# A change to a kernel

A Trainium2 kernel in raw Bass. Each change is traced through the code before it is run; then its result is given, and at the end why.

## The inputs

From the reference program:

~~~python
D_MODEL = 1024
BATCH = 1
SEQ = 256
DEPTH = 1
GRID_W = 64
N_META = 16
EPS = 1e-6
NA_HEADS = 8
NA_HEAD_DIM = 64
NA_WIDTH = NA_HEADS * NA_HEAD_DIM
NA_WIN_H = 8
NA_WIN_W = 16
HG_HEADS = 4
HG_DK = 128
HG_DV = 128
HG_KDIM = HG_HEADS * HG_DK
HG_VDIM = HG_HEADS * HG_DV
HG_CHUNK = 16
D_FF = 4 * D_MODEL
IN_SPLIT = (NA_WIDTH, NA_WIDTH, NA_WIDTH,
            HG_KDIM, HG_KDIM, HG_KDIM, HG_VDIM, HG_VDIM,
            D_MODEL, D_MODEL)
IN_COLS = sum(IN_SPLIT)
DEPTH_2 = 2
CHUNK = 64
POOL_WINDOWS = (2, 4, 8, 16)
POOL_GROUP = D_MODEL // 4
POOL_WIDTH = 4 * POOL_GROUP
SGU_LEN = 128
SGU_HEAD_DIM = 128
SGU_WIDTH = D_MODEL
SGU_HEADS = SGU_WIDTH // SGU_HEAD_DIM
GLA_HEADS = 4
GLA_KW = D_MODEL // 2
GLA_VW = D_MODEL
GLA_DK = GLA_KW // GLA_HEADS
GLA_DV = GLA_VW // GLA_HEADS
GLA_RANK = 16
GLA_TAU = 16.0
SB_HEAD_DIM = 128
SB_WIDTH = D_MODEL
SB_HEADS = SB_WIDTH // SB_HEAD_DIM
SB_QBLOCK = 128
EVEN_IN = sum(EVEN_SIZES)
ODD_IN = sum(ODD_SIZES)
N_ODD = DEPTH_2 // 2
def setup_inputs(seed=0):
    out = dict(first_inputs(seed))
    for name, value in second_inputs(seed + 1).items():
        if name != "x":
            out[name + "_2"] = value
    return out
def setup_inputs(seed=0):
    import zlib
    import numpy as np
    out = dict(_drawn_inputs(seed))
    spreads = {}
    factors = {'hg_norm': 3.026,
     'na_rpb': 6.484,
     'hg_lb_logits': 3.232,
     'pool_scale_2': 4.539,
     'sgu_norm_g_2': 8.0,
     'sgu_b_2': 3.517,
     'gla_gate_b_2': 7.006,
     'gla_norm_g_2': 8.0}
    for name, (base, spread) in spreads.items():
        noise = np.random.default_rng([zlib.crc32(name.encode()), seed]).standard_normal(out[name].shape)
        drawn = base * np.exp(spread * noise) if base else spread * noise
        out[name] = __import__('jax').numpy.asarray(drawn.astype(out[name].dtype))
    for name, factor in factors.items():
        out[name] = (out[name] * factor).astype(out[name].dtype)
    return out
~~~

## The kernel

This version passes the check below. Parts that the changes do not touch are left out, as marked.

~~~python
from contextlib import ExitStack
import numpy as np
import concourse.bass as bass
from concourse import mybir
F32 = mybir.dt.float32
F32R = mybir.dt.float32r
U8 = mybir.dt.uint8
ALU = mybir.AluOpType
ACT = mybir.ActivationFunctionType
AX = mybir.AxisListType
EPS = 1e-6
NRAW = 6
# ... lines 13 to 17 left out
PCOLS = {}
# ... lines 19 to 23 left out
CCOLS = {}
# ... lines 25 to 32 left out
def plan():
# ... lines 34 to 57 left out
    first = len(out)
# ... lines 59 to 103 left out
class Counts:
    def __init__(self, sem):
        self.sem, self.sems, self.n, self.last, self.value, self.by = sem, {}, {}, {}, {}, {}
# ... lines 107 to 109 left out
    def of(self, name):
        name = SHARE.get(name, name)
        if name not in self.sems:
            self.sems[name] = self.sem("s_" + name)
# ... lines 114 to 134 left out
class Engine:
    def __init__(self, real):
        self.real, self.reached = real, {}
    def wait_ge(self, sem, value):
        if self.reached.get(sem.name, 0) < value:
            self.reached[sem.name] = value
            self.real.wait_ge(sem, value)
    def dma_start(self, *a, **k):
        return self.real.dma_start(*a, **k)
# ... lines 144 to 241 left out
def build(nc, ws, par, cst, msk, xt, xk, biasd, negwd, late, bsd, wtd, crd, out):
# ... lines 243 to 246 left out
    with ExitStack() as ctx:
        def sbt(stack, name, shape, dt=F32):
            return stack.enter_context(nc.sbuf_tensor(name, shape, dt))
        def sem(name):
            return ctx.enter_context(nc.semaphore(name))
        c = Counts(sem)
# ... lines 253 to 279 left out
        crow = sbt(ctx, "crow", [128, 1024])
        anew, gw = crow[:, 0:512], crow[:, 512:768]
# ... lines 282 to 297 left out
        bias = sbt(pna, "bias", [128, 8, 416])
        negw = sbt(pna, "negw", [128, 416])
        rsK = sbt(pna, "rsK", [128, 288])
        phk = ExitStack()
        hK = sbt(phk, "hK", [128, 8, 272])
# ... lines 303 to 345 left out
        shc = sbt(ph2, "shc", [128, 9])
        nfs = sbt(ph2, "nfs", [128, 8])
        pml = ExitStack()
        u2 = [sbt(pml, f"u2{i}", [128, 256]) for i in range(3)]
        rs2 = sbt(pml, "rs2", [128, 256])
        pml.close()
        ph3 = ExitStack()
        aP = sbt(ph3, "aP", [128, 8, 272])
        s1 = sbt(ph3, "s1", [128, 2, 272])
        s2 = sbt(ph3, "s2", [128, 2, 272])
        pf = [sbt(ph3, f"pf{i}", [128, 2, 256]) for i in range(2)]
        ga = sbt(ph3, "ga", [128, 8, 256])
        gb = sbt(ph3, "gb", [128, 8, 256])
        vp = sbt(ph3, "vp", [128, 32])
        vn = sbt(ph3, "vn", [128, 2, 1024])
        wT = sbt(ph3, "wT", [128, 8, 128])
        bS = sbt(ph3, "bS", [128, 8, 128])
        ss = sbt(ph3, "ss", [128, 2, 8])
        uT = aP
        ph3.close()
        pho = ExitStack()
        gc = sbt(pho, "gc", [128, 8, 256])
        gd = sbt(pho, "gd", [128, 8, 256])
        go2 = flat(gd).rearrange("p (b k n) -> p b k n", b=2, k=8)
        pgl = ExitStack()
        gq = sbt(pgl, "gq", [128, 4, 256])
        gk = sbt(pgl, "gk", [128, 4, 256])
        gv = sbt(pgl, "gv", [128, 2, 1024])
        KI = sbt(pgl, "KI", [128, 4, 256])
        K2 = sbt(pgl, "K2", [128, 4, 128])
        K3 = sbt(pgl, "K3", [128, 4, 128])
        At = [sbt(pgl, f"At{i}", [128, 384]) for i in range(2)]
        glr = sbt(pgl, "glr", [128, 256])
        A1 = sbt(pgl, "A1", [128, 4, 256])
        A2 = sbt(pgl, "A2", [128, 4, 256])
        A3 = sbt(pgl, "A3", [128, 4, 256])
        dl = sbt(pgl, "dl", [128, 4, 4])
        oG = [flat(z[:, 2 * i:2 * i + 2, :]) for z in (A2, A3) for i in range(2)]
        pgl.close()
        psb = ExitStack()
        kqv = [[sbt(psb, f"{n}{i}", [128, 2, 256]) for n in ("sq_", "sk_", "sv_")] for i in range(3)]
        zs = [sbt(psb, f"zs{i}", [128, 384]) for i in range(3)]
        sl = [sbt(psb, f"sl{i}", [128, 384]) for i in range(3)]
        neg = sbt(psb, "neg", [128, 256], F32R)
        sbt(psb, "slpad", [128, 48])
        slp = [[sbt(psb, f"sl{n}{i}", [128, 384], F32R) for n in "hl"] for i in range(2)]
        psb.close()
        pho.close()
        ph2.close()
        banks = [ctx.enter_context(nc.psum_tensor(f"bank{i}", [128, 512], F32)) for i in range(8)]
        bank_of = {}
        def bk(*key):
            return banks[bank_of[key]] if c.known or key in bank_of else banks[0]
        AT_ONCE = ("mlp", "even", "fin", "odd")
        ALONE = ("k", "oo2", "zf", "a", "qk", "glr")
        def tile(label, t, n=256):
            if label in ALONE:
                return bk(label, t)[:, 0:n]
            return bk(label.rstrip("0123") if label[:4] == "down" else label, t // 2)[
                :, 256 * (t % 2):256 * (t % 2) + 256]
        def par_(name, i=0, n=1):
            a = PCOLS[name][0]
            return P[:, a + i:a + i + n]
        def pars(name):
            return par_(name, 0, PCOLS[name][1])
        def cst_(name, n=None):
            a, w = CCOLS[name]
            return C[:, a:a + (n or w)]
        def lbc(which, d, j):
            i = {"fa": 0, "fb": 3, "kc": 4, "nkc": 5}[which]
            return lbw[:, i, 4 * d + j:4 * d + j + 1]
        def wide(x, g):
            return x[:, 2 * g:2 * g + 2, :]
        raw_sem = [sem(f"raw{i}") for i in range(NRAW)]
        x_sem = [sem(f"l_x{i}") for i in range(4)]
        one = {n: sem("l_" + n) for n in ("cst", "par", "crow", "bias", "negw", "h", "msk", "wT", "bS", "late", "w0", "out")}
        def landed(i):
            return raw_sem[i % NRAW], 16 * (i // NRAW + 1)
        even0, odd0 = unit_of["even_in", 0, 0], unit_of["odd_in", 0, 0]
        def low_at(j):
            return at("low", j)
        def slot(i):
            return raw[:, i % NRAW, :]
        def streams(j):
            _, name, _, _, col, _ = items[mats[j]]
            return any(name == n and c0 <= col < c1 for n, c0, c1 in (
                ("w_in", 1024, 1536), ("w_in", 3072, 3584), ("even_in", 2048, 3072), ("odd_in", 1024, 2048),
                ("odd_in", 4112, 5136)))
        def half(j):
            n = j % NSPLIT
            o = 32 if n % 2 != streams(j) else 0
            return wh[:, n, o:o + 1024], wl[:, n, o:o + 1024]
        def last_unit(name, k0, c):
            return "unit", unit_of[name, k0, c]
        xa_end = {"x2": last_unit("w_in", 4, 5888), ("up", 1): last_unit("w_o", 4, 768),
                  ("up", 3): last_unit("w_down", 12, 768), "even": last_unit("w_down", 28, 768),
                  "odd": last_unit("even_in", 4, 4864)}
        H3 = "p (h c) -> p h c"
        def last_of(v, b, i):
            x = v[:, :, i:i + 1]
            return bass.AP(x.tensor, x.offset, [list(x.ap[0]), list(x.ap[1]), [0, b]])
        def halves(a, b):
            v = a.rearrange("p h (g two b) -> p (h g) two b", two=2, b=b)
            return v[:, :, 0, :], v[:, :, 1, :]
        def four(x):
            return x[:, :, :].rearrange("p h (c t) -> p (h c) t", t=64)
        def scores(b, hh):
            v = AT[:, 2 * hh:2 * hh + 2, :].rearrange("p h (a c) -> p h a c", c=128)
            return v[:, :, 1:3, :] if b == 128 else v[:, :, 0::3, :]
        HALVES = ((0, 128), (128, 256))
        MADE = {"even": {3: (0, 1), 4: (2,), 5: (3, 4), 6: (5,), 7: (6, 7)},
                "odd": {3: (0, 1), 4: (2, 3), 5: (4,), 6: (5,), 7: (6,), 8: (7,)}}
        LEFT = {"even": {4: 0, 6: 1, 8: 2, 10: 3}, "odd": {5: 0, 7: 1, 9: 2, 11: 3}}
        LEVELS = (0, 1, 2, 4, 8, 16, 32, 64, 128, 256)
        b_end = {("up", 0): last_unit("w_hg_out", 0, 768), ("up", 2): last_unit("w_down", 4, 768),
                 "ya0": last_unit("w_down", 20, 768), ("xu", "even"): last_unit("w_up", 4, 3840),
                 "p": last_unit("even_in", 4, 768), "yb0": last_unit("pool_w", 4, 0),
                 ("xu", "odd"): last_unit("even_out", 4, 768), "ya1": last_unit("odd_in", 4, 768),
                 "yb1": last_unit("even_out", 12, 768)}
        u_end = {0: b_end["up", 0], 1: xa_end["up", 1], 2: b_end["up", 2], 3: xa_end["up", 3]}
        def u_parts(g):
            return (B0, XA)[g % 2]
# ... lines 468 to 478 stand in the diff
                if i == 4:
                    e.dma_start(C[:, :], cst).then_inc(one["cst"], 16)
                if i == mats[even0 + AHEAD] + NRAW:
                    e.wait_ge(*at("x2_low", 7))
                    e.wait_ge(*at("x2_high", 7))
                    e.dma_start(wT[:, :, :], wtd).then_inc(one["wT"], 16)
                    e.dma_start(bS[:, :, :], bsd).then_inc(one["bS"], 16)
                if i >= NRAW:
                    if items[i - NRAW][0] == "m":
                        e.wait_ge(*low_at(mats.index(i - NRAW)))
                    else:
                        e.wait_ge(*at("ada", i - NRAW))
                        if i - NRAW == last_ada:
                            e.dma_start(crow[:, :], late).then_inc(one["late"], 16)
                e.dma_start(slot(i), ws[i]).then_inc(raw_sem[i % NRAW], 16)
            for g in range(4):
                e.wait_ge(*at("out", g))
                b, k = g // 2, 4 * (g % 2)
                e.dma_start(out[:, b, k:k + 4, :], go2[:, b, k:k + 4, :]).then_inc(one["out"], 16)
            e.wait_ge(one["out"], 64)
        def tensor_program(e):
            c.start("pe")
            sums = []
            def between():
                for f in sums:
                    f()
            w = Walk(unit_of, nothing, between)
            class Banks:
                def __init__(self, base):
                    self.base, self.freed, self.i = base, [()] * 4, 0
                def take(self, *key):
                    while self.freed[self.i % 4] is None:
                        self.i += 1
                    n = self.i % 4
                    self.i += 1
                    for event in self.freed[n]:
                        e.wait_ge(*at(*event))
                    self.freed[n] = None
                    bank_of[key] = self.base + n
                    return banks[self.base + n]
                def give(self, key, *events):
                    self.freed[bank_of[key] - self.base] = events
            main, side = Banks(0), Banks(4)
            def three(dst, a, b, first, last, low_first):
                for n, (i, j) in enumerate([(1, 0), (0, 0), (0, 1)] if low_first else [(0, 1), (0, 0), (1, 0)]):
                    m = e.matmul(dst, a[i], b[j], start=first and n == 0, stop=last and n == 2)
                return m
            def three_wide(dst, a, b, first, last):
                width = dst.shape[1]
                for n, (i, j) in enumerate([(0, 1), (0, 0), (1, 0)]):
                    for c in range(0, width, 256):
                        m = e.matmul(dst[:, c:c + 256], a[i], b[j][:, c:c + 256], start=first and n == 0 and c == 0,
                                     stop=last and n == 2 and c + 256 == width)
                return m
            def two_wide(dst, a, b, first, last):
                width = dst.shape[1]
                for n in range(2):
                    for c in range(0, width, 256):
                        m = e.matmul(dst[:, c:c + 256], a, b[n][:, c:c + 256], start=first and n == 0 and c == 0,
                                     stop=last and n == 1 and c + 256 == width)
                return m
            def t_tiles(label, name, c0, c1, X, ready, freed, k0=0, nk=8, n0=0, n1=256, width=256, xk=0, t0=0,
                        ring_of=lambda t: main):
                if label not in ALONE:
                    t_pairs(label, name, c0, c1, X, ready, freed, main, k0, t0, None, nk, n0, xk)
                    return
                def start(tiles):
                    for t in tiles:
                        ring_of(t).take(label, t)
                def unit(j, q, kn, tiles):
                    if j == 0:
                        e.wait_ge(*at("first_low", 0))
# ... lines 551 to 556 left out
                    for k, b, t in todo:
                        if j == 0 and k == 2 and b == 0:
                            e.wait_ge(*low_at(j))
                        for event in ready(xk + q + k):
# ... lines 561 to 563 left out
                        m = three(bk(label, t)[:, 0:n1 - n0], (hi[:, k, s], lo[:, k, s]),
                                  (X[0][:, xk + q + k, n0:n1], X[1][:, xk + q + k, n0:n1]),
# ... lines 566 to 573 left out
            def first(label, name, X, site):
                t_tiles(label, name, 0, 1024, X, unnormed(site), lambda t: [(label + "_scaled", t)], n1=258,
                        ring_of=lambda t: side if t in (4, 5) else main)
            def t_pairs(label, name, c0, c1, X, ready, freed, ring, k0=0, t0=0, group=None, nk=8, n0=0, xk=0):
# ... lines 578 to 583 left out
                def unit(j, q, kn, tiles):
                    e.wait_ge(*low_at(j))
                    hi, lo = (x.rearrange("p (k n) -> p k n", n=256) for x in half(j))
                    for k in range(4):
                        for event in ready(xk + q + k):
                            e.wait_ge(*at(*event))
                        for b, t in enumerate(tiles):
                            s = slice(128 * b, 128 * b + 128)
                            m = three(of(tile(label, t)), (hi[:, k, s], lo[:, k, s]),
                                      (cols(X[0][:, xk + q + k, :]), cols(X[1][:, xk + q + k, :])),
# ... lines 594 to 626 left out
            def square_sum(site, k, *freed):
# ... lines 628 to 630 left out
                e.wait_ge(one["cst"], 16)
# ... lines 632 to 650 left out
            X, XM = XA, (XAh, XAl)
            units = []
            def mean_squares():
                units.append(0)
                if len(units) == 3:
# ... lines 656 to 658 left out
                    e.wait_ge(one["cst"], 16)
# ... lines 660 to 668 left out
            def attention():
                for s in range(10):
# ... lines 671 to 684 left out
                    if 1 <= s <= 8:
                        S, ps = sP[(s - 1) % 3], side.take("turn", s - 1)
                        e.wait_ge(*at("prob", s - 1))
                        e.wait_ge(one["cst"], 16)
# ... lines 689 to 799 left out
            t_tiles("hg", "w_hg_out", 0, 1024, (B0h, B0l),
                    lambda k: [("hg_high", k - 4), ("hg_low", k - 4)], lambda t: [("hg_mix", t)], nk=4, xk=4)
# ... lines 802 to 818 left out
            first("a", "even_in", F1, "even")
# ... lines 820 to 844 left out
            def sgu():
                for hh in range(8):
                    ps = side.take("sgu", hh)
                    e.wait_ge(*at("vn_norm", 1))
                    e.wait_ge(*at("wT", 0))
                    for b in range(2):
                        m = e.matmul(ps[:, 128 * b:128 * b + 128], vn[:, b, 128 * hh:128 * hh + 128], wT[:, hh, :],
# ... lines 852 to 871 left out
            def odd_first():
                for step in range(1, 12):
                    if step == 6:
                        ps = [side.take("lr", g) for g in range(2)]
                        e.wait_ge(*at("glr", 0))
                        e.wait_ge(one["late"], 16)
# ... lines 878 to 951 left out
            first("qk", "odd_in", F0, "odd")
# ... lines 953 to 1020 left out
        def scalar_program(e):
# ... lines 1022 to 1028 left out
            def feed_for(j):
                for i, u, it in feed.until(j + 1 + LEAD):
                    if it[0] == "m":
# ... lines 1032 to 1034 left out
                        if u == 0:
                            e.copy(half(u)[0][:, 512:1024], slot(i)[:, 512:1024]).then_inc(*up("high", u))
                        else:
                            e.copy(half(u)[0], slot(i)).then_inc(*up("high", u))
            w = Walk(unit_of, feed_for, nothing)
            class Ring:
                def __init__(self, n):
                    self.freed, self.i = [()] * n, 0
                def take(self):
                    while self.freed[self.i % len(self.freed)] is None:
                        self.i += 1
                    n = self.i % len(self.freed)
                    self.i += 1
                    for event in self.freed[n]:
                        e.wait_ge(*at(*event))
                    self.freed[n] = None
                    return n
                def give(self, n, *events):
                    self.freed[n] = events
            squares, thr = Ring(4), Ring(2)
            def tiles(label, name, c0, c1, leave, **k):
                w.tiles(label, name, c0, c1, nothing, nothing, leave, **k)
            def tanh_of(label, t, ps, event):
                n = thr.take()
                e.wait_ge(*at("mm", (label, t)))
                e.activation(th[n][:, 0:ps.shape[1]], ps, ACT.Tanh, scale=0.5).then_inc(*up("tanh", event))
                th_at[event] = n
                return n
            def silu(label):
                def leave(ts):
                    for t in ts:
                        n = tanh_of(label, t, tile(label, t), (label, t))
                        thr.give(n, ("silu", (label, t)))
                return leave
            def to(label, dst, name, event, scale=None, n=256):
                def leave(ts):
                    for t in ts:
                        e.wait_ge(*at("mm", (label, t)))
                        if scale is None:
                            e.copy(dst(t), tile(label, t, n)).then_inc(*up(name, event(t)))
                        else:
                            e.mul(dst(t), tile(label, t, n), scale(t)).then_inc(*up(name, event(t)))
                return leave
            def square(site, k, event, scale=1.0):
                n = squares.take()
                e.wait_ge(*at(*event))
                e.activation(sq[n][:, 0:256], h[:, k, 16:272], ACT.Square, scale=scale).then_inc(*up("sq", (site, k)))
                sq_at[site, k] = n
                if k == 0:
                    return
                if k < 6 or site in AT_ONCE:
                    squares.give(n, ("sq_add", (site, k)))
                else:
                    squares.give(n, ("sums", (site, k)))
                if k == 7:
                    squares.give(sq_at[site, 0], ("sums", (site, 7 if site in AT_ONCE else 5)))
            def rsqrt(site, ps, N, after, rs=rsB):
                e.wait_ge(*at(*after))
                e.activation(lnb[:, 0:N], ps, ACT.Ln, bias=EPS, scale=1.0 / 1024).then_inc(*up("ln", site))
                e.wait_ge(*now("ln"))
                e.activation(rs[:, 0:N], lnb[:, 0:N], ACT.Exp, scale=-0.5).then_inc(*up("rs", site))
            def unnormed_high(site, dst, k, event, scale):
                e.wait_ge(*at(*event))
                e.activation(dst[:, k, 0:256], h[:, k, 16:272], ACT.Identity, scale=scale).then_inc(
                    *up("xu_high", (site, k)))
            def shift_high(dst, layer):
                e.copy(dst[:, :, 256:258], bc(adaT[:, layer, 0:8], [[1, 8], [0, 2]])).then_inc(
                    *up("shift_high", layer))
            def shifted_high(site, layer, k):
                e.wait_ge(*at("xn", (site, k)))
                e.wait_ge(*at("mm", xa_end[site]))
                e.activation(XAh[:, k, 16:272], va[k % 3], ACT.Identity, bias=adaT[:, layer, k:k + 1]).then_inc(
                    *up("xa_high", (site, k)))
            def shifted(label, t, dst, name):
                e.wait_ge(*at(label + "_scaled", t))
                e.activation(dst, dst, ACT.Identity, bias=shc[:, t:t + 1]).then_inc(*up(name, t))
# ... lines 1111 to 1117 stand in the diff
                    e.wait_ge(one["w0"], 16)
                    e.copy(half(0)[0][:, 0:512], slot(0)[:, 0:512]).then_inc(*up("first_high", 0))
                if k in (1, 5):
                    feed_for(k // 4 - LEAD)
            for k in range(8):
                e.activation((vt[k // 2 % 3] if k % 2 else sq[k // 2])[:, :], hK[:, k, :], ACT.Square).then_inc(
                    *up("sq", ("mix", k)))
                if k in (1, 5):
                    feed_for(2 + k // 4 - LEAD)
                if k == 5:
                    e.wait_ge(*at("sq_pair", 0))
            feed_for(0)
            rsqrt("mix", bk("sums", "mix")[:, 0:272], 272, ("sums", ("mix", 7)), rsK)
            e.dma_start(h[:, :, :], xt).then_inc(one["h"], 16)
            e.dma_start(bias[:, :, :], biasd).then_inc(one["bias"], 16)
            e.dma_start(negw[:, :], negwd).then_inc(one["negw"], 16)
            def scaled():
                for _ in range(8):
                    yield
                for k in range(8):
                    e.wait_ge(*at("xn", ("mix", k)))
                    e.copy(XAh[:, k, 0:272], vt_of("mix", k)[:, :]).then_inc(*up("xa_high", ("mix", k)))
                    if k % 2:
                        yield
            scaling = scaled()
            w.side.append(scaling)
            tiles("k", "w_in", 512, 1024, nothing)
            tiles("q", "w_in", 0, 512, nothing)
            table(EXP_SET)
            for i in (1, 2):
                e.wait_ge(*at("lb", ("diff", i)))
                e.activation(lbw[:, i, :], lbw[:, i, :], ACT.Exp).then_inc(*up("par", ("lb", i)))
            def attention():
                for s in range(10):
                    if s < 8:
                        S, nm = sP[s % 3], nmr[s % 3]
                        e.wait_ge(*at("most", s))
                        for b in range(2):
                            e.activation(S[:, 208 * b:208 * b + 208], S[:, 208 * b:208 * b + 208], ACT.Exp,
                                         bias=nm[:, b:b + 1], accum_out=nm[:, 2 + b:3 + b]).then_inc(
                                             *up("exp", (s, b)))
                        yield
                    if 1 <= s <= 8:
                        hh = s - 1
                        ps = bk("turn", hh)
                        e.wait_ge(*at("turn", hh))
                        if hh >= 3:
                            e.wait_ge(*at("pv", (hh - 3) // 2))
                        e.copy(PT[hh % 3][:, :], ps[:, 0:256])
                        e.copy(PTm[hh % 3][:, :], ps[0:112, 256:512]).then_inc(*up("turned", hh))
                        yield
                    if s >= 2:
                        if s % 2:
                            p = s // 2 - 1
                            e.wait_ge(*at("pv", p))
                            e.copy(by_eights(B0h[:, p, :]), eights(bk("pv", p)[:, 0:256])).then_inc(*up("na_high", p))
                        yield
            def v_out(col):
                for b in range(3):
                    e.wait_ge(*at("mm", ("v", 0, b)))
                    n = 112 if b == 2 else 128
                    e.mul(vM[:, :] if b == 2 else vN[:, b, :], bk("v", 0, b)[0:n, :], rcol[0:n, 2 * b:2 * b + 1]).then_inc(
                        *up("v", (0, b)))
            def meta_rows(label, N, M):
                def leave(col):
                    for b in range(3):
                        d, n = (M[:, :], 32) if b == 0 else (N[:, b - 1, :], 128)
                        e.wait_ge(*at("mm", (label, col, b)))
                        e.copy(d, bk(label, col, b)[0:n, :]).then_inc(*up(label, (col, b)))
                return leave
            def rows(label, name, c0, c1, leave):
                w.rows(label, name, c0, c1, nothing, nothing, leave)
            w.side[:] = [in_turn(scaling, attention())]
            w.steps = 2
            e.dma_start(crow[:, :], crd).then_inc(one["crow"], 16)
# ... lines 1193 to 1206 left out
            e.dma_start(m32, msk).then_inc(one["msk"], 16)
            e.wait_ge(one["crow"], 16)
            e.activation(flat(gna[:, 0:4, :]), crow[:, :], ACT.Tanh, scale=0.5).then_inc(*up("par", "c"))
            def recurrence():
# ... lines 1211 to 1253 left out
                for r in range(2):
                    v = flat((SF if r == 0 else EP)[0][:, :, :])
                    e.wait_ge(*at("ro_sum", 2 * r + 1))
                    e.activation(v, bk("rsum", r)[:, :], ACT.Ln, bias=EPS, scale=1.0 / 128).then_inc(*up("ro_ln", r))
# ... lines 1258 to 1314 left out
            def up0_out(ts):
                up_to("up0", 0)(ts)
                if ts[0] == 4:
                    e.wait_ge(*at("sums", ("mlp", 7)))
                    e.activation(lnb[:, 0:256], bk("sums", "mlp")[:, 0:256], ACT.Ln, bias=EPS,
# ... lines 1320 to 1324 left out
                    e.activation(nfs[:, :], nfs[:, :], ACT.Ln, bias=EPS).then_inc(*up("par", "final_ln"))
                    e.wait_ge(*now("par"))
                    e.activation(nfs[:, :], nfs[:, :], ACT.Exp, scale=0.5).then_inc(*up("par", "final"))
            tiles("up0", "w_up", 0, 1024, up0_out)
            def down_out(ts):
# ... lines 1330 to 1336 left out
                e.wait_ge(*at("par", "final"))
# ... lines 1338 to 1345 left out
            def scaled_even():
                for step in range(1, 11):
                    if step == 2:
                        e.wait_ge(*at("sums", ("even", 7)))
                        e.activation(lnb[:, 0:256], bk("sums", "even")[:, 0:256], ACT.Ln, bias=EPS * EPS,
# ... lines 1351 to 1390 left out
            def ga_out(ts):
                if ts[0] == 0:
                    e.wait_ge(*at("vn_mean", 1))
                    e.activation(ss[:, :, 4:5], ss[:, :, 4:5], ACT.Ln, bias=EPS, scale=1.0 / 1024).then_inc(
# ... lines 1395 to 1439 left out
            def odd_first():
                a2 = [flat(wide(A2, g)) for g in range(2)]
                for step in range(1, 12):
                    if step == 2:
                        rsqrt("odd", bk("sums", "odd")[:, 0:256], 256, ("sums", ("odd", 7)))
                    if step == 5:
                        e.wait_ge(*at("glr_norm", 0))
                        e.activation(glr[:, :], glr[:, :], ACT.Identity, bias=shc[:, 8:9]).then_inc(
# ... lines 1448 to 1453 left out
                    for g in range(2):
                        if step == 7 + g:
                            e.wait_ge(*at("lr", g))
                            for j in range(2):
                                hh = 2 * g + j
                                x = e.activation(A2[:, hh, :], bk("lr", g)[:, 256 * j:256 * j + 256], ACT.Abs,
                                                 bias=par_("gate_b", hh))
                            x.then_inc(*up("la", ("abs", g)))
                        if step == 9 + g:
# ... lines 1463 to 1465 left out
                            e.activation(a2[g], a2[g], ACT.Ln, bias=1.0).then_inc(*up("la", ("ln", g)))
                    yield
            def gla():
# ... lines 1469 to 1503 left out
                for r in range(2):
                    v = flat(wide(A1, r))
                    e.wait_ge(*at("go_sum", 2 * r + 1))
                    e.activation(v, bk("gsum", r)[:, :], ACT.Ln, bias=EPS, scale=1.0 / 256).then_inc(*up("go_ln", r))
# ... lines 1508 to 1532 left out
            def breaking(hh):
# ... lines 1534 to 1545 left out
                e.activation(l[:, :], l[:, :], ACT.Ln, bias=1.0).then_inc(*up("sb_s", (hh, 2)))
# ... lines 1547 to 1598 left out
            for b in range(2):
                n = slice(128 * b, 128 * b + 128)
                e.wait_ge(*at("sums", ("out", 7, b)))
                e.activation(lnb[:, n], bk("sums", ("out", b))[:, n], ACT.Ln, bias=EPS, scale=1.0 / 1024).then_inc(
# ... lines 1603 to 1605 left out
        def vector_program(e):
            c.start("dve")
            feed = Feed(items)
            def feed_for(j):
                for i, u, it in feed.until(j + 1 + AHEAD):
                    if it[0] == "m":
                        e.wait_ge(*at("high", u))
                        hi, lo = half(u)
                        c = slice(512 if u == 0 else 0, 1024)
                        e.tensor_tensor(lo[:, c], slot(i)[:, c], hi[:, c].bitcast(F32), ALU.subtract).then_inc(
                            *up("low", u))
                        if it[5] == 128:
                            hi, lo = (z.rearrange("p (k n) -> p k n", n=16)[:, 1::2, :] for z in (hi, lo))
                            e.wait_ge(*now("low"))
                            e.tensor_copy(hi, lo).then_inc(*up("beside", 0))
                        continue
                    _, layer, t = it
                    e.wait_ge(*landed(i))
                    e.wait_ge(*at("vs", "c"))
                    e.scalar_tensor_tensor(slot(i), slot(i), 0.5, crow[:, :], ALU.mult, ALU.mult,
                                           accum_out=adaT[:, layer, t:t + 1]).then_inc(*up("ada", i))
                    if t % 8 == 7:
                        v = adaT[:, layer, t - 7:t + 1]
                        e.wait_ge(*now("ada"))
                        e.tensor_tensor(v, v, par_("ada_b", 24 * layer + t - 7, 8), ALU.add).then_inc(
                            *up("ada_out", (layer, t // 8)))
                    if t == 15:
                        e.wait_ge(*now("ada_out"))
                        e.scalar_tensor_tensor(G1[:, layer, :], adaT[:, layer, 8:16], 1.0,
                                               par_("norm_g", 8 * layer, 8), ALU.add, ALU.mult).then_inc(
                                                   *up("G", layer))
            w = Walk(unit_of, feed_for, nothing)
            vfreed, vnext = [()] * 3, [0]
            def take_vt(*key):
                n = vnext[0] % 3
                vnext[0] += 1
                for event in vfreed[n]:
                    e.wait_ge(*at(*event))
                vt_at[key] = n
                return vt[n]
            def free_vt(key, *events):
                vfreed[vt_at[key]] = events
            def low(dst, v, high, name, event):
                e.wait_ge(*at(*high))
                e.tensor_tensor(dst[1], v, dst[0].bitcast(F32), ALU.subtract).then_inc(*up(name, event))
            def unnormed_low(site, dst, k, gain):
                e.wait_ge(*at("xu_high", (site, k)))
                e.scalar_tensor_tensor(dst[1][:, k, 0:256], h[:, k, 16:272], gain, dst[0][:, k, 0:256].bitcast(F32),
                                       ALU.mult, ALU.subtract).then_inc(*up("xu_low", (site, k)))
            def shift_low(dst, layer):
                e.wait_ge(*at("shift_high", layer))
                e.tensor_tensor(dst[1][:, :, 256:258], bc(adaT[:, layer, 0:8], [[1, 8], [0, 2]]),
                                dst[0][:, :, 256:258].bitcast(F32), ALU.subtract).then_inc(*up("shift_low", layer))
            def shifted_tokens(site, layer, gain, rs, step):
                def low_of(k):
                    e.wait_ge(*at("xa_high", (site, k)))
                    e.scalar_tensor_tensor(XAl[:, k, 16:272], va[k % 3], adaT[:, layer, k:k + 1],
                                           XAh[:, k, 16:272].bitcast(F32), ALU.add, ALU.subtract).then_inc(
                                               *up("xa_low", (site, k)))
                for k in MADE[site].get(step, ()):
                    e.wait_ge(*at("rs", site))
                    if k < 3:
                        for event in vfreed[k]:
                            e.wait_ge(*at(*event))
                        vfreed[k] = [("xa_low", (site, k + (3 if k > 1 else 6)))]
                    else:
                        e.wait_ge(*at("xa_low", (site, k - 3)))
                    e.scalar_tensor_tensor(va[k % 3], h[:, k, 16:272], gain[:, k:k + 1], rs, ALU.mult,
                                           ALU.mult).then_inc(*up("xn", (site, k)))
                    if k:
                        low_of(k - 1)
                    if k == 7:
                        low_of(7)
            def times_norm(label, t, dst, rs):
                e.wait_ge(*at("mm", (label, t)))
                e.tensor_copy(shc[:, t:t + 1], bk(label, t)[:, 256:257])
                e.tensor_tensor(dst, bk(label, t)[:, 0:256], rs, ALU.mult).then_inc(*up(label + "_scaled", t))
            for n in range(4):
# ... lines 1684 to 1690 stand in the diff
                if k == 0:
                    e.wait_ge(*at("first_high", 0))
                    hi, lo = half(0)
                    e.tensor_tensor(lo[:, 0:512], slot(0)[:, 0:512], hi[:, 0:512].bitcast(F32), ALU.subtract).then_inc(
                        *up("first_low", 0))
                if k in (1, 5):
                    feed_for(k // 4 - AHEAD)
            for k in range(0, 8, 2):
                v = take_vt("mean", k)
                e.wait_ge(*at("sq", ("mix", k + 1)))
                e.tensor_tensor(sq[k // 2][:, :], sq[k // 2][:, :], v[:, :], ALU.add).then_inc(*up("sq_pair", k))
                free_vt(("mean", k), ("sq_pair", k))
                if k in (0, 4):
                    feed_for(2 + k // 4 - AHEAD)
                if k:
                    e.wait_ge(*at("sq_pair", k))
                    if k > 2:
                        e.wait_ge(*at("sq_sum", k - 2))
                    e.tensor_tensor(sq[0][:, :], sq[0][:, :], sq[k // 2][:, :], ALU.add).then_inc(*up("sq_sum", k))
            def scaled():
                def low_of(k):
                    low((XAh[:, k, 0:272], XAl[:, k, 0:272]), vt_of("mix", k)[:, :], ("xa_high", ("mix", k)), "xa_low",
                        ("mix", k))
                for k in range(8):
                    v = take_vt("mix", k)
                    if k == 0:
                        for _ in range(8):
                            yield
                    e.wait_ge(*at("rs_nat", 0))
                    e.wait_ge(one["h"], 16)
                    e.scalar_tensor_tensor(v[:, :], h[:, k, :], par_("norm_mix", k), rsB[:, :], ALU.mult,
                                           ALU.mult).then_inc(*up("xn", ("mix", k)))
                    free_vt(("mix", k), ("xa_low", ("mix", k)))
                    if k:
                        low_of(k - 1)
                    if k == 7:
                        low_of(7)
                        e.tensor_copy(XAh[:, :, META2:META2 + 16], XAh[:, :, 0:16])
                        e.wait_ge(*at("xa_low", ("mix", 7)))
                        e.tensor_copy(XAh[:, :, META2 + 16:META2 + 32], XAl[:, :, 0:16]).then_inc(*up("meta2", 0))
                    if k % 2:
                        yield
            def tiles(label, name, c0, c1, leave, **k):
                w.tiles(label, name, c0, c1, nothing, nothing, leave, **k)
            def rows(label, name, c0, c1):
                w.rows(label, name, c0, c1, nothing, nothing, nothing)
            def silu(label, dst):
                def leave(ts):
                    for t in ts:
                        silu_of(label, t, dst(t), (label, t))
                return leave
            def silu_of(label, t, dst, event):
                e.wait_ge(*at("tanh", (event[0], event[1] | 1)))
                e.scalar_tensor_tensor(dst, th_of(event)[:, 0:256], 1.0, tile(label, t), ALU.add,
                                       ALU.mult).then_inc(*up("silu", event))
            def k_out(ts):
                for t in ts:
                    e.wait_ge(*at("mm", ("k", t)))
                    e.wait_ge(*at("rs", "mix"))
                    e.tensor_tensor(kT[:, t, 0:272], bk("k", t)[:, 0:272], rsK[:, 0:272], ALU.mult).then_inc(*up("kT", t))
            def q_out(ts):
                for t in ts:
                    e.wait_ge(*at("mm", ("q", t)))
                    e.scalar_tensor_tensor(qT[:, t, :, :], in_halves(tile("q", t)), 0.125, both_halves(rsK), ALU.mult,
                                           ALU.mult).then_inc(*up("qT", t))
            scaling = scaled()
            w.side.append(scaling)
            tiles("k", "w_in", 512, 1024, k_out)
            tiles("q", "w_in", 0, 512, q_out)
            e.tensor_scalar(hp[:, 0:4], pars("hg_norm"), 0.5, None, ALU.mult).then_inc(*up("vs", "hp0"))
            e.tensor_scalar(hp[:, 4:12], pars("pool_scale"), 0.5, None, ALU.mult).then_inc(*up("vs", "hp1"))
            e.tensor_scalar(hp[:, 12:20], pars("gla_g"), 0.5, None, ALU.mult).then_inc(*up("vs", "hp"))
            lb4 = pars("lb").rearrange("p (d l h) -> p d l h", d=2, l=2)
# ... lines 1764 to 1768 left out
            e.wait_ge(*at("par", ("lb", 2)))
# ... lines 1770 to 1781 left out
            def attention():
                def mask(hh):
                    e.wait_ge(one["bias"], 16)
                    e.wait_ge(one["negw"], 16)
                    e.tensor_tensor(bias[:, hh, :], bias[:, hh, :], negw[:, :], ALU.add).then_inc(*up("bias", hh))
# ... lines 1787 to 1790 left out
                def score(hh):
                    S, nm, ps = sP[hh % 3], nmr[hh % 3], bk("scores", hh)
                    e.wait_ge(*at("scores", hh))
                    e.wait_ge(*at("bias", hh))
                    if hh >= 3:
                        e.wait_ge(*at("turn", hh - 3))
                    e.tensor_tensor(S[:, :], ps[:, 0:416], bias[:, hh, :], ALU.add).then_inc(*up("score", hh))
# ... lines 1798 to 1847 left out
            e.wait_ge(one["msk"], 16)
            e.tensor_copy(K8[:, :, :].rearrange("p l c -> p (l c)"), m32).then_inc(*up("masks", 0))
            e.wait_ge(*at("par", "c"))
            e.scalar_tensor_tensor(crow[:, :], flat(gna[:, 0:4, :]), 1.0, crow[:, :], ALU.add, ALU.mult).then_inc(
# ... lines 1852 to 2019 left out
            e.wait_ge(one["wT"], 16)
            e.tensor_tensor(wT[:, :, :], wT[:, :, :], bc(cst_("tril"), [[0, 8], [1, 128]]), ALU.mult).then_inc(
                *up("wT", 0))
# ... lines 2023 to 2025 left out
            def late(name, j, n):
# ... lines 2027 to 2029 left out
            def sgu():
                for hh in range(8):
                    e.wait_ge(*at("sgu", hh))
                    e.wait_ge(one["bS"], 16)
                    e.scalar_tensor_tensor(
                        uT[:, hh, 16:272].rearrange("p (a c) -> p a c", a=2),
                        bk("sgu", hh)[:, 0:256].rearrange("p (a c) -> p a c", a=2), par_("sgu_g", hh),
                        bc(bS[:, hh, :], [[0, 2], [1, 128]]), ALU.mult, ALU.add).then_inc(*up("sgu_z", hh))
# ... lines 2038 to 2047 left out
            def pool_product(n):
                feed_for(unit_of["pool_w", 4 * n, 0])
                for t in range(4 * n, 4 * n + 4):
# ... lines 2051 to 2056 left out
                    if t % 4:
                        late("ya0", t - 1, 0)
                late("ya0", 4 * n + 3, 0)
# ... lines 2060 to 2070 left out
            def gb_out(ts):
                silu("gb", lambda t: gb[:, t, :])(ts)
                if ts[0]:
                    for t in ts:
                        late("yb0", t - 2, 1)
# ... lines 2076 to 2084 left out
            def eo0_out(ts):
                if ts[0] == 0:
                    e.wait_ge(*at("ada_out", (0, 2)))
                    for t in (6, 7):
                        late("yb0", t, 1)
# ... lines 2090 to 2132 left out
            def log_decay(g):
# ... lines 2134 to 2138 left out
                e.wait_ge(one["late"], 16)
# ... lines 2140 to 2216 left out
            def breaking(hh):
# ... lines 2218 to 2228 left out
                e.tensor_tensor(z[:, :], bk("after", hh)[:, 0:384], z[:, :], ALU.add).then_inc(*up("sb_sum", hh))
# ... lines 2230 to 2240 left out
                if len(owed) > 1:
                    late("yb1", owed.pop(0), 1)
# ... lines 2243 to 2251 left out
            while owed:
                late("yb1", owed.pop(0), 1)
# ... lines 2254 to 2275 left out
        def gpsimd_program(e):
# ... lines 2277 to 2425 left out
            def gla():
# ... lines 2427 to 2437 left out
                for i in range(2):
                    e.memset(At[i][:, 0:64], 0.0).then_inc(*up("at_zero", ("first", i)))
# ... lines 2440 to 2510 left out
def constants():
# ... lines 2512 to 2523 left out
    cst = np.concatenate([c[n] for n in CCOLS], axis=1).astype(np.float32)
    msk = np.zeros((128, 7, 128))
    for n in range(7):
        b = 1 << n
        msk[:, n, :] = (i[:, None] // (2 * b) == i[None, :] // (2 * b)) & (i[:, None] // b != i[None, :] // b)
    return cst, msk.reshape(128, 896).astype(np.float32)
def kernel(**inputs):
# ... lines 2531 to 2538 left out
    ws = np.empty((len(items), 128, 1024), np.float32)
    for n, it in enumerate(items):
        if it[0] == "m":
            _, name, k, nk, c, w = it
            ws[n] = mats[name][128 * k:128 * (k + nk), c:c + w].reshape(nk, 128, w).transpose(1, 0, 2).reshape(128, -1)
        else:
            _, layer, t = it
            ws[n] = x["ada_w_2"][layer, :, 128 * t:128 * t + 128].T
    low_rank = ws[items.index(("m", "odd_in", 0, 8, 2048, 128))].reshape(128, 8, 8, 16)
# ... lines 2548 to 2554 left out
    par = np.concatenate([cols(p[n]) for n in PCOLS], axis=1)
    cst, msk = constants()
# ... lines 2557 to 2563 left out
    bias, negw = np.zeros((128, 8, 416), np.float32), np.zeros((128, 416), np.float32)
    for b in range(2):
        for j, key in enumerate(keys[b]):
            if key >= 0:
                q = slice(128 * b, 128 * b + 128)
                dc = np.clip(col[key] - col[q], -15, 15) + 15
                bias[:, :, 208 * b + j] = x["na_rpb"][0][:, row[key] - row[q] + 7, dc].T
                first = np.clip(col[q] - 8, 0, 48)
                negw[:, 208 * b + j] = np.where((col[key] >= first) & (col[key] < first + 16), 0.0, -1e30)
    bs = np.broadcast_to(x["sgu_b_2"][0][None], (128, 8, 128))
    wt = x["sgu_w_2"][0].transpose(2, 0, 1)
    late = np.zeros((128, 1024), np.float32)
    late[:, 0:512] = np.arange(512) % 64 > 0
    for n in range(8):
        late[16 * n:16 * n + 16, 512:768] = x["gla_gate_w_2"][0][:, 256 * (n // 2 % 2):256 * (n // 2 % 2) + 256]
    arrays = {"ws": ws, "par": par, "cst": cst, "msk": msk, "xt": xt, "xk": xt[:, :, own], "bias": bias, "negw": negw, "late": late,
              "bs": bs, "wt": wt, "crow": np.broadcast_to(x["c_2"].reshape(1, 1024), (128, 1024))}
# ... lines 2581 to 2589 left out
~~~

## The check

Each version is built for the chip and then run in the instruction-level simulator with its race detector on. The run must end, and the outputs must be finite and agree with the reference within bounds. A version can fail by a data race, a semaphore race, a deadlock, NaN or inf, wrong values, a read of memory that it has not written, or a refusal by the build. The simulator fills memory that was never written with NaN and refuses most reads of bytes that still belong to an earlier tile. The race detector takes semaphore waits and drains, with what follows from them, as order. Queue order serves between TensorE's matmuls and transposes, except in the row-tile case below; on another engine it does not order a compute instruction's write after an earlier compute instruction's read, whatever the distance. It also counts as data races, when nothing orders them, two engines on one PSUM bank and 32-partition quadrant, reads included; two matmuls from different row tiles of one tiling mode into one bank and quadrant; and two Pool instructions in which different Q7 cores both read or both write the same 16 partitions, the cores being counted from each operand's start partition. A wait on an engine's compute instruction covers its earlier compute instructions. Most reads of SBUF or PSUM bytes last written under another tensor's name are refused, padding included.

## Change 1, to the kernel above

~~~diff
--- before.py
+++ after.py
@@ -468,11 +468,12 @@
         def sync_program(e):
             c.start("sp")
             e.dma_start(P[:, :], par).then_inc(one["par"], 16)
-            for n in range(3):
+            e.dma_start(hK[:, 0:1, :], xk[:, 0:1, :]).then_inc(x_sem[0], 16)
+            e.dma_start(slot(0)[:, 0:512], ws[0][:, 0:512]).then_inc(one["w0"], 16)
+            e.dma_start(hK[:, 1:2, :], xk[:, 1:2, :]).then_inc(x_sem[0], 16)
+            e.dma_start(slot(0)[:, 512:1024], ws[0][:, 512:1024]).then_inc(raw_sem[0], 16)
+            for n in (1, 2):
                 e.dma_start(hK[:, 2 * n:2 * n + 2, :], xk[:, 2 * n:2 * n + 2, :]).then_inc(x_sem[n], 16)
-                if n == 0:
-                    e.dma_start(slot(0)[:, 0:512], ws[0][:, 0:512]).then_inc(one["w0"], 16)
-                    e.dma_start(slot(0)[:, 512:1024], ws[0][:, 512:1024]).then_inc(raw_sem[0], 16)
             for i in range(1, len(items)):
                 if i == 2:
                     e.dma_start(hK[:, 6:8, :], xk[:, 6:8, :]).then_inc(x_sem[3], 16)
@@ -1111,7 +1112,7 @@
             table(LN_SET)
             e.wait_ge(one["par"], 16)
             for k in range(8):
-                e.wait_ge(x_sem[k // 2], 16)
+                e.wait_ge(x_sem[k // 2], 32 if k == 1 else 16)
                 e.activation(XUh[:, k, 0:272], hK[:, k, :], ACT.Identity, scale=par_("norm_mix", k)).then_inc(
                     *up("xu_high", ("mix", k)))
                 if k == 0:
@@ -1684,7 +1685,7 @@
                 e.memset(banks[4 + n][:, :], 0.0).then_inc(*up("cleared", n))
             e.wait_ge(one["par"], 16)
             for k in range(8):
-                e.wait_ge(x_sem[k // 2], 16)
+                e.wait_ge(x_sem[k // 2], 32 if k == 1 else 16)
                 e.wait_ge(*at("xu_high", ("mix", k)))
                 e.scalar_tensor_tensor(XUl[:, k, 0:272], hK[:, k, :], par_("norm_mix", k), XUh[:, k, 0:272].bitcast(F32),
                                        ALU.mult, ALU.subtract).then_inc(*up("xu_low", ("mix", k)))
~~~

### Trace

1. The diff, hunk by hunk.
   - Hunk 1 (`sync_program`): the load of `hK[:, 0:2, :]` from `xk` becomes two loads, `hK[:, 0:1, :]` and `hK[:, 1:2, :]`. Both carry `.then_inc(x_sem[0], 16)`. The first half of `slot(0)` (on `one["w0"]`) now sits between them, and the second half (on `raw_sem[0]`) follows them. The loop shrinks from `range(3)` to `(1, 2)`.
   - Hunk 2 (ScalarE): the wait before reading `hK[:, k, :]` becomes `32 if k == 1 else 16` on `x_sem[k // 2]`.
   - Hunk 3 (VectorE): the same change in the loop that writes `XUl`.

2. The new transfers, for shape and coverage. `hK` is `[128, 8, 272]` fp32, so one `k` slice is 272 * 4 = 1088 bytes on each of 128 partitions. The two loads cover indices 0 and 1. The loop with n = 1, 2 covers 2:4 and 4:6. The untouched `if i == 2` line covers 6:8 on `x_sem[3]`. All eight rows are still written once and no row is written twice. `ws[0]` columns 0:512 and 512:1024 each still go to `slot(0)` once. Source and destination slices agree in shape, fp32 to fp32, so no cast is asked of the SP queue. No allocation changes, so space is unaffected. Coverage and legality close.

3. The weight half-loads. `one["w0"]` still gets a single 16, waited for by `e.wait_ge(one["w0"], 16)` before the ScalarE copy into `half(0)[0][:, 0:512]`. `raw_sem[0]` still gets 16 for item 0, and `landed(0)` gives `raw_sem[0], 16`. The two halves touch disjoint columns. The moved position alters only issue order; each keeps its own semaphore. This closes.

4. The values of `x_sem[n]` under the new increments. `x_sem[0]` receives 16 from the `hK[:, 0:1, :]` load and 16 from the `hK[:, 1:2, :]` load, ending at 32. `x_sem[1]`, `x_sem[2]` and `x_sem[3]` each end at 16. Running the wait in hand 2:
   - k = 0: `x_sem[0]` >= 16.
   - k = 1: `x_sem[0]` >= 32.
   - k = 2: `x_sem[1]` >= 16; k = 3 asks the same and the `reached` dictionary drops it.
   - k = 6, 7: `x_sem[3]` >= 16.

   Every value is attainable. `Engine.wait_ge` drops a wait only when `self.reached` is already at least the value, so 32 after 16 on `x_sem[0]` is emitted. No deadlock comes from the counts: the loads wait for nothing on SP that precedes them.

5. Does the wait at k = 1 cover both loads? 32 is the sum of all increments ever posted to `x_sem[0]` in the printed lines, so reaching it needs both loads complete. The read of `hK[:, 1, :]` is ordered on ScalarE. VectorE asks for the same 32. This closes.

6. Does the wait at k = 0 prove that `hK[:, 0, :]` has landed? The lines on SP are
   `e.dma_start(hK[:, 0:1, :], xk[:, 0:1, :]).then_inc(x_sem[0], 16)`
   `e.dma_start(slot(0)[:, 0:512], ws[0][:, 0:512]).then_inc(one["w0"], 16)`
   `e.dma_start(hK[:, 1:2, :], xk[:, 1:2, :]).then_inc(x_sem[0], 16)`.
   No `wait_ge` stands between the first and the third, so SP issues the second `hK` load while the first may still be in flight. The third line does not depend on any consumer either.

7. What the 16 is made of. The Trainium skill's page on DMA bandwidth and descriptors says that a DMA's increment is made of single increments from up to 16 engines that finish independently, and that with two DMAs in flight on one semaphore a wait for the earlier one can pass before it has wholly landed, because the later one's early completions fill the count. It asks for one semaphore per in-flight slot. It also says completion is not first-in-first-out per issuing engine. A 128-partition load uses all 16 engines here. A possible count: 15 engines have finished the first load and one has finished the second; `x_sem[0]` reads 16 while one engine's eight partitions of `hK[:, 0, :]` are missing. The intervening `w0` load makes this unlikely but orders nothing.

8. Who is exposed. ScalarE at k = 0 runs `e.activation(XUh[:, 0, 0:272], hK[:, 0, :], ACT.Identity, ...)` straight after `wait_ge(x_sem[0], 16)`. The earlier `one["par"]` wait concerns `P` only. VectorE at k = 0 makes the same 16 wait and also waits for `xu_high`, itself posted by that ScalarE instruction, so it inherits the same gap. The wait value 16 can thus be met by increments of either load: it is exactly a wait that different increments can meet.

9. Is there another order that would separate the increments? The second load would have to be issued after the k = 0 wait had passed, or after the first load had landed. SP has no such wait in hunk 1. For comparison, `raw_sem[i % NRAW]` is also reused with rising values, but each reuse at `i >= NRAW` stands behind `low_at(...)` or `at("ada", ...)`, whose producers come after a consumer's `landed` wait. So the ring never has two loads outstanding on one semaphore. `one["out"]` does take four loads, but its only wait is for 64, the total. `x_sem[0]` is the one place in the printed lines where an intermediate value is awaited with two unordered transfers outstanding.

10. Later readers of `hK`. The `ACT.Square` loop on ScalarE reads `hK[:, k, :]` after all eight waits on that engine, with 32 already reached for `x_sem[0]`. It is covered. Whether a left-out line also waits on `x_sem` is not visible; it would not repair the k = 0 wait.

11. Weighing. Coverage, shapes, attainable counts and the k = 1 wait close. The k = 0 wait does not: `wait_ge(x_sem[0], 16)` stands against two unordered increments of 16 on one semaphore. The ambiguity exists on every schedule, since nothing in the program orders the second load's increment with that wait. The unprotected read of `hK[:, 0, :]` follows from it and would appear only as a consequence; wrong or unwritten values need an unlucky finishing order. The forecast is that the race detector reports a semaphore race on `x_sem[0]`.

Verdict before the run: it fails with a semaphore race (chance of passing: 6 in 100).

### Result

The version failed with a semaphore race.

~~~text
SemaphoreRace: Activation (I-8293) waits for semaphore $106 l_x0 >= 16, which can be met by SP (I-53) (incremented it to 16) and also by SP (I-55) (incremented it to 32): on hardware the wait may pass after either.
~~~

## Trying a fix

Step 7 found this fault: the wait is ScalarE's I-8293 at k = 0 for `l_x0` >= 16, and the rival increments are the SP loads I-53 (row 0) and I-55 (row 1). Counting row 1 into `x_sem[1]`'s total separates them without another semaphore.

~~~diff
--- before.py
+++ after.py
@@ -471,5 +471,5 @@
             e.dma_start(hK[:, 0:1, :], xk[:, 0:1, :]).then_inc(x_sem[0], 16)
             e.dma_start(slot(0)[:, 0:512], ws[0][:, 0:512]).then_inc(one["w0"], 16)
-            e.dma_start(hK[:, 1:2, :], xk[:, 1:2, :]).then_inc(x_sem[0], 16)
+            e.dma_start(hK[:, 1:2, :], xk[:, 1:2, :]).then_inc(x_sem[1], 16)
             e.dma_start(slot(0)[:, 512:1024], ws[0][:, 512:1024]).then_inc(raw_sem[0], 16)
             for n in (1, 2):
@@ -1113,5 +1113,5 @@
             e.wait_ge(one["par"], 16)
             for k in range(8):
-                e.wait_ge(x_sem[k // 2], 32 if k == 1 else 16)
+                e.wait_ge(x_sem[1 if k == 1 else k // 2], 32 if 1 <= k <= 3 else 16)
                 e.activation(XUh[:, k, 0:272], hK[:, k, :], ACT.Identity, scale=par_("norm_mix", k)).then_inc(
                     *up("xu_high", ("mix", k)))
@@ -1686,5 +1686,5 @@
             e.wait_ge(one["par"], 16)
             for k in range(8):
-                e.wait_ge(x_sem[k // 2], 32 if k == 1 else 16)
+                e.wait_ge(x_sem[1 if k == 1 else k // 2], 32 if 1 <= k <= 3 else 16)
                 e.wait_ge(*at("xu_high", ("mix", k)))
                 e.scalar_tensor_tensor(XUl[:, k, 0:272], hK[:, k, :], par_("norm_mix", k), XUh[:, k, 0:272].bitcast(F32),
~~~

`x_sem[0]` now has one load of 16. `x_sem[1]` has two, for row 1 and rows 2:4, and its printed waits ask for the total, 32. SP issues both loads before anything waits for row 1, so no deadlock follows. The price is that row 1 waits for rows 2:4. A left-out wait for 16 on `x_sem[1]` would race, but none is likely. Chance of passing: 93 in 100.

The patched version passed the check.

The run confirms that the race on `x_sem[0]` is gone and that no wait refused by the check is left; the patched version was not run on a chip. The patch cures the fault but adds more order than needed: row 1 now also waits for rows 2:4. The early start at row 0 is kept. The forecast's "none is likely" was a guess at left-out lines. Its "before anything waits for row 1" is too strong: no line orders SP's loads before another engine reaches that wait. No deadlock follows because SP waits for nothing ahead of either load.

## Why change 1 failed

The rule, from the message and from the Trainium skill's page on DMA bandwidth and descriptors: where two loads on one semaphore can be in flight together, a wait for the first one's count does not prove that the first has landed. The wait would be safe if the second load's increments were ordered after it, or after the increments that it counts. Before the change, one load of `hK[:, 0:2, :]` posted to `x_sem[0]`, so 16 was the total.

A run on a chip could go wrong too: by that page, ScalarE may read stale bytes (not run).

The trace in hindsight. The forecast before the first run was right, and by the true cause. Steps 6 to 8 decided it.

Step 9 has one slip: "`one["out"]` does take four loads". Those four transfers write `out` from `go2`, so they are stores; the wait for 64 is their total, as stated. The patched version rests on the same pattern: two loads on `x_sem[1]`, and a wait for 32.

Step 9 also says the `raw_sem` producers come after a `landed` wait. For matrix items no such wait is printed, and lines 1032 to 1034 of ScalarE's `feed_for` are left out; the printed one serves the `ada` items.

To carry over. When one DMA is split into two on the same semaphore so that a consumer can start early, check whether any wait asks for less than the total with both in flight; if so, give the part awaited early a semaphore of its own, or issue the other part only after that wait or after the first part has landed. Unordered parts that share a semaphore may be awaited only at their total.
